# A change to a kernel

A Trainium2 kernel in raw Bass. Each change is traced through the code before it is run; then its result is given, and at the end why.

## The inputs

From the reference program:

~~~python
D_MODEL = 1024
BATCH = 1
SEQ = 1024
DEPTH = 1
D_MIX = D_MODEL
HEAD_DIM = 64
D_HYENA = D_MIX // 2
D_FOURIER = D_MIX - D_HYENA
N_HYENA_HEADS = D_HYENA // HEAD_DIM
N_FOURIER_GROUPS = D_FOURIER // HEAD_DIM
N_MIX_HEADS = N_HYENA_HEADS + N_FOURIER_GROUPS
D_IN_PROJ = 3 * D_HYENA + D_FOURIER
SHORT_CONV = 3
FILTER_EMB = 33
FILTER_BANDS = (FILTER_EMB - 1) // 2
FILTER_ORDER = 64
N_INNER_MLPS = 2
DECAY_FAST_PCT = 0.3
DECAY_SLOW_PCT = 1.5
DECAY_TARGET = 1e-2
N_GROUPS = 4
EXPERTS_PER_GROUP = 8
N_EXPERTS = N_GROUPS * EXPERTS_PER_GROUP
TOP_K = 2
D_EXPERT = D_MODEL // 2
MOE_BLOCK = 128
EPS = 1e-6
CHUNK = 64
BAND_CHUNKS = 9
ATTN_HEADS = 8
ATTN_WIDTH = ATTN_HEADS * HEAD_DIM
POOL_WINDOWS = (2, 4, 8, 16)
POOL_GROUPS = len(POOL_WINDOWS)
POOL_WIDTH = D_MODEL // 2
POOL_GROUP_DIM = POOL_WIDTH // POOL_GROUPS
MAX_REL_DIST = 256
N_REL = 2 * MAX_REL_DIST + 1
D_FF = 2816
CONV_WIDTH = 3
N_BRANCH = 2
_drawn_inputs = setup_inputs
def setup_inputs(seed=0):
    out = dict(first_inputs(seed))
    for name, value in second_inputs(seed + 1).items():
        if name != "x":
            out[name + "_2"] = value
    return out
def setup_inputs(seed=0):
    import zlib
    import numpy as np
    out = dict(_drawn_inputs(seed))
    spreads = {}
    factors = {'f_b_in': 3.695,
     'f_freq': 3.945,
     'b_group': 5.377,
     'b_router': 4.203,
     'b_gate_2': 8.0,
     'rel_bias_2': 6.346,
     'conv_b_2': 6.838}
    for name, (base, spread) in spreads.items():
        noise = np.random.default_rng([zlib.crc32(name.encode()), seed]).standard_normal(out[name].shape)
        drawn = base * np.exp(spread * noise) if base else spread * noise
        out[name] = jnp.asarray(drawn.astype(out[name].dtype))
    for name, factor in factors.items():
        out[name] = (out[name] * factor).astype(out[name].dtype)
    return out
~~~

## The kernel

This version passes the check below. Parts that the changes do not touch are left out, as marked.

~~~python
from contextlib import ExitStack, contextmanager
import numpy as np
import concourse.bass as bass
from concourse import mybir
ALU = mybir.AluOpType
ACT = mybir.ActivationFunctionType
AX_X = mybir.AxisListType.X
F32 = mybir.dt.float32
I32 = mybir.dt.int32
F32R = mybir.dt.float32r
P = 128
SEQ = 1024
D = 1024
TT = SEQ // P
KT = D // P
# ... lines 16 to 19 left out
HEAD = 64
# ... lines 21 to 27 left out
GROUPS = 4
PER_GROUP = 8
EXPERTS = GROUPS * PER_GROUP
D_EXPERT = 512
CAP = 88
OVER = 2 * SEQ // (CAP + 1)
FULL_BLOCKS = (SEQ + CAP - 1) // CAP
BLOCKS = EXPERTS + OVER
NOWHERE = 4 * SEQ
NL = GROUPS + EXPERTS
UNIT = 2 * D
OWN_SLOTS = 9
RAW_SLOTS = OWN_SLOTS + TT * D // UNIT
SPLIT_SLOTS = 4
def _units():
    order = [(0, i) for i in range(4)]
# ... lines 44 to 48 left out
UNITS = _units()
# ... lines 50 to 65 left out
FT = D_FF // P
# ... lines 67 to 81 left out
    at, n = COLS[name]
# ... lines 83 to 85 left out
    def __init__(self, sem):
        self.sem = sem
        self.n = 0
# ... lines 89 to 102 left out
    def __init__(self, nc, m, mem, name, slots, shape, raw, raw_in=None, first_raw=None, parts=None):
        self.nc = nc
        self.raw = raw
        self.first_raw = first_raw or raw
        self.high_part, self.rest_part = parts or [mem.enter_context(nc.sbuf_tensor(f"{name}_{part}", [P, slots] + shape, F32R))
                                                   for part in ("high", "rest")]
        self.raw_in = raw_in or [m.sem(f"{name}_raw_in{s}") for s in range(slots)]
        self.high_done = [m.sem(f"{name}_high_done{s}") for s in range(slots)]
        self.rest_done = [m.sem(f"{name}_rest_done{s}") for s in range(slots)]
        self.used = [m.sem(f"{name}_used{s}") for s in range(slots)]
    def place(self, s, use):
        return (self.first_raw if isinstance(use, int) and use == 0 else self.raw)[s]
    def load(self, engine, s, use, source, first=False):
        if not first:
            engine.wait_ge(self.rest_done[s], use)
        engine.dma_start(self.place(s, use), source).then_inc(self.raw_in[s], 16)
    def high(self, act, s, use, first=False):
        act.wait_ge(self.raw_in[s], (use + 1) * 16)
        if not first:
            act.wait_ge(self.used[s], use)
        self.nc.scalar.activation(self.high_part[:, s], self.place(s, use), ACT.Copy).then_inc(self.high_done[s], 1)
    def rest(self, dve, s, use):
        dve.wait_ge(self.high_done[s], use + 1)
        self.nc.vector.tensor_tensor(self.rest_part[:, s], self.place(s, use), self.high_part[:, s].bitcast(F32), ALU.subtract) \
            .then_inc(self.rest_done[s], 1)
# ... lines 128 to 133 left out
        def sb(part, shape):
            return mem.enter_context(nc.sbuf_tensor(f"{name}_{part}", shape, F32R))
        self.nc, self.xT, self.weight, self.raw, self.ps = nc, xT, weight, raw, ps
        self.w = sb("w_high", [P, KT, D]), sb("w_rest", [P, KT, D])
        self.x = sb("x_high", [P, 2, KT, P]), sb("x_rest", [P, 2, KT, P])
        self.raw_in = raw_in
# ... lines 140 to 144 left out
    def load(self, engine):
        for k in range(2, KT):
            engine.dma_start(self.raw[k], self.weight[k * P:(k + 1) * P, :]).then_inc(self.raw_in[k], 16)
# ... lines 148 to 163 left out
    def tile_product(self, pe, t, free, count, between=None):
# ... lines 165 to 182 left out
class Filter:
    def __init__(self, nc, m, mem):
# ... lines 185 to 188 left out
        self.w_in = mem.enter_context(nc.sbuf_tensor("f_w_in", [P, F_ORDER], F32))
# ... lines 190 to 210 left out
def project_first(nc, m, A, hT, filt):
    with ExitStack() as mem:
        sem = m.sem
        S = 2
        PAIRS = 3
# ... lines 216 to 218 left out
        ring = SplitRing(nc, m, mem, "proj_w", S, [KT, P], [m.res[:, s, :].rearrange("p (k c) -> p k c", k=KT) for s in range(S)])
        weights = A["w_in"][0].rearrange("(k p) n -> p k n", p=P)
# ... lines 221 to 228 left out
        scaled = m.zT[:, 0:2, :]
# ... lines 230 to 237 left out
        scaled_done = sem("norm1_scaled_done")
        turned = sem("norm1_turned")
        full_done = sem("norm1_full_done")
        high_done = sem("norm1_high_done")
# ... lines 242 to 497 left out
def transform_mixes(nc, m, A, filt):
    with ExitStack() as mem:
        def sb(name, shape, dt=F32):
            return mem.enter_context(nc.sbuf_tensor(name, shape, dt))
        sem = m.sem
# ... lines 503 to 514 left out
        V = flat.rearrange("p (g r f c) -> p g r f c", g=2, r=4, c=BANK)
# ... lines 516 to 745 left out
        def _(dve):
# ... lines 747 to 792 left out
            for f in range(2):
                filtered(f)
                filtered(f + 2)
                spread = V[:, :, :, f, :].rearrange("p g r c -> p (g r) c")
# ... lines 797 to 814 left out
def head_norm_route(nc, m, A):
    with ExitStack() as mem:
        def sb(name, shape, dt=F32):
            return mem.enter_context(nc.sbuf_tensor(name, shape, dt))
        sem = m.sem
        router = m.router
        NH = D // HEAD
        pick = sb("head_pick", [P, KT, NH])
        spread = sb("head_spread", [NH, KT, P])
# ... lines 824 to 834 left out
        norm_rstd = sb("norm2_rstd", [P, TT])
        raw = m.K[:].rearrange("p a b f c -> p (a b f c)").rearrange("p (n c) -> p n c", c=SEQ)
        scaled = raw[:, 0:2, :]
        hT = raw[:, 2:4, :].rearrange("p s (k c) -> p s k c", k=KT)
        squares = raw[:, 4, :]
        g_row = raw[:, 5, :]
        ps_w = mem.enter_context(nc.psum_tensor("w_out_ps", [P, 2, 2, BANK], F32))
        ps_t = mem.enter_context(nc.psum_tensor("norm2_ps", [P, 2, BANK], F32))
        ps_l = mem.enter_context(nc.psum_tensor("logit_ps", [P, BANK], F32))
        ps_m = mem.enter_context(nc.psum_tensor("head_mean_ps", [P, BANK], F32))
# ... lines 845 to 850 stand in the diff
        g_in = sem("norm2_gamma_in")
# ... lines 852 to 863 left out
        x_rest_done = sem("mix_rest_done")
        tile_done = sem("w_out_tile_done")
        added = sem("w_out_added")
# ... lines 867 to 869 left out
        scaled_done = sem("norm2_scaled_done")
        turned = sem("norm2_turned")
        hT_done = sem("norm2_hT_done")
# ... lines 873 to 878 stand in the diff
        @block.sync
        def _(sp):
            sp.dma_start(pick[:], A["head_pick"]).then_inc(tables_in, 16)
            sp.dma_start(spread[:], A["head_spread"]).then_inc(tables_in, 16)
# ... lines 883 to 891 stand in the diff
            for s in range(2):
# ... lines 893 to 895 left out
        def _(pool):
            nc.gpsimd.memset(router.w[:], 0.0).then_inc(router.blank, 1)
            for c in range(KT):
                if c >= 2:
# ... lines 900 to 905 stand in the diff
                for c in range(KT):
# ... lines 907 to 909 left out
            def across(h):
                pe.wait_ge(rstd_split, h + 1)
                for c in range(KT):
                    n = h * KT + c
                    if n >= 4:
                        pe.wait_ge(normed, n - 3)
# ... lines 916 to 922 stand in the diff
                if t >= 2:
                    pe.wait_ge(added, t - 1)
# ... lines 925 to 947 stand in the diff
                for k in range(KT):
                    last = nc.tensor.matmul(ps_m[H * (k % 2):H * (k % 2 + 1), 0:P], router.w[:, k, :], hT[:, t % 2, k, :],
                                            start=(k < 2), stop=(k >= KT - 2))
                last.then_inc(logitT_mm, 1)
            def logits(t):
                pe.wait_ge(logitT_kept, t + 1)
# ... lines 954 to 959 stand in the diff
            mean(0)
            mean(1)
            pe.wait_ge(spread_done, 1)
# ... lines 963 to 978 stand in the diff
            logits(TT - 1)
        @block.scalar
        def _(act):
            def weight_high(k):
                act.wait_ge(m.w_out_in[k], 16)
                nc.scalar.activation(w_high[:, k, :], raw[:, k, :], ACT.Copy).then_inc(w_high_done, 1)
# ... lines 985 to 999 left out
            def norm(t):
                act.wait_ge(added, t + 1)
                if t == 0:
                    act.wait_ge(w_rest_done, KT)
                else:
                    act.wait_ge(tile_squared, t)
                nc.scalar.activation(squares, m.res[:, t, :], ACT.Square, accum_out=sums[:, t:t + 1]).then_inc(tile_squared, 1)
                act.wait_ge(tile_squared, t + 1)
                nc.scalar.activation(rms[:, t:t + 1], sums[:, t:t + 1], ACT.Sqrt, bias=m.eps[:], scale=1.0 / D) \
                    .then_inc(tile_rms, 1)
            def keep(t):
                act.wait_ge(turned, t + 1)
                if t >= 2:
                    act.wait_ge(logitT_mm, t - 1)
                nc.scalar.activation(hT[:, t % 2, :, :].rearrange("p (b k) c -> p b (k c)", b=2), ps_t[:], ACT.Copy) \
                    .then_inc(hT_done, 1)
            def keep_logits(t):
                act.wait_ge(logitT_mm, t + 1)
                if t:
                    act.wait_ge(router.logit_mm, t)
                nc.scalar.activation(logitT[:], ps_m[:, 0:P], ACT.Copy).then_inc(logitT_kept, 1)
# ... lines 1021 to 1039 left out
            for t in range(TT):
                if t + 2 < TT:
# ... lines 1042 to 1052 stand in the diff
            def weight_rest(k):
                dve.wait_ge(w_high_done, k + 1)
                nc.vector.tensor_tensor(w_rest[:, k, :], raw[:, k, :], w_high[:, k, :].bitcast(F32), ALU.subtract) \
# ... lines 1056 to 1061 left out
            def head_normed(h):
                here = slice(h * BANK, (h + 1) * BANK)
                for c in range(KT):
                    dve.wait_ge(spread_mm, h * KT + c + 1)
                    nc.vector.scalar_tensor_tensor(out=m.mixT[:, c, here], in0=m.mixT[:, c, here],
                                                   scalar=col(m.params, "mix_g", c), in1=spread_banks[c % 4],
                                                   op0=ALU.mult, op1=ALU.mult).then_inc(normed, 1)
            def tile_rest(t):
                dve.wait_ge(x_high_done, t + 1)
                nc.vector.tensor_tensor(x_rest[:, t % 2, :, :], m.mixT[:, :, t * P:(t + 1) * P],
                                        x_high[:, t % 2, :, :].bitcast(F32), ALU.subtract).then_inc(x_rest_done, 1)
            def add(t):
                dve.wait_ge(tile_done, t + 1)
# ... lines 1075 to 1086 stand in the diff
                                               scalar=norm_rstd[:, t:t + 1],
                                               in1=g_row.rearrange("p (c k) -> p c k", k=KT), op0=ALU.mult,
                                               op1=ALU.mult).then_inc(scaled_done, 1)
            nc.vector.tensor_tensor(router_pick[:], m.ident[:, 0:NL], m.ident[:, P // 2:P // 2 + NL], ALU.add) \
# ... lines 1091 to 1099 left out
            head_rstd(1)
            tile_rest(1)
# ... lines 1102 to 1115 stand in the diff
        with nc.sbuf_tensor("mixT", [P, KT, SEQ], F32) as m.mixT:
            with nc.sbuf_tensor("zT", [P, HT, SEQ], F32) as m.zT:
                with nc.sbuf_tensor("hT1_high", [P, KT, SEQ], F32R) as high, \
                        nc.sbuf_tensor("hT1_rest", [P, KT, SEQ], F32R) as rest, ExitStack() as mem:
                    filt = Filter(nc, m, mem)
                    project_first(nc, m, A, (high, rest), filt)
                transform_mixes(nc, m, A, filt)
            head_norm_route(nc, m, A)
class Router:
    def __init__(self, nc, m, mem):
        def sb(name, shape, dt=F32):
            return mem.enter_context(nc.sbuf_tensor(name, shape, dt))
        self.b = sb("router_b", [P, NL])
        self.before = sb("before", [P, P])
# ... lines 1130 to 1133 left out
        self.logits = sb("logits", [P, TT, NL])
        self.loaded = m.sem("router_in")
        self.logit_mm = m.sem("logit_mm")
        self.blank = m.sem("router_w_blank")
    def load(self, sp, A):
        sp.wait_ge(self.blank, 1)
        sp.dma_start(self.w[:, :, 0:NL], A["w_router"].rearrange("(p k) n -> p k n", p=P)).then_inc(self.loaded, 16)
        sp.dma_start(self.b[:], A["b_router"].to_broadcast([P, NL])).then_inc(self.loaded, 16)
        sp.dma_start(self.before[:], A["before"]).then_inc(self.loaded, 16)
        sp.dma_start(self.idx[:], A["index_rows"].to_broadcast([P, 2, EXPERTS])).then_inc(self.loaded, 16)
# ... lines 1144 to 1169 stand in the diff
    def load(self, engine, n):
        if n >= RAW_SLOTS:
            engine.wait_ge(self.rest_done, n - RAW_SLOTS + 1)
        e, i = UNITS[n]
        engine.dma_start(self.place(n % RAW_SLOTS, i), self.source(e, i)).then_inc(self.raw_in[n % RAW_SLOTS], 16)
    def high(self, act, n):
        act.wait_ge(self.raw_in[n % RAW_SLOTS], 16 * (n // RAW_SLOTS + 1))
        if n >= SPLIT_SLOTS:
            act.wait_ge(self.used, n - SPLIT_SLOTS + 1)
        self.nc.scalar.activation(self.high_part[:, n % SPLIT_SLOTS, :], self.raw[n % RAW_SLOTS], ACT.Copy) \
            .then_inc(self.high_done, 1)
    def rest(self, dve, n):
        dve.wait_ge(self.high_done, n + 1)
        s = n % SPLIT_SLOTS
        self.nc.vector.tensor_tensor(self.rest_part[:, s, :], self.raw[n % RAW_SLOTS],
                                     self.high_part[:, s, :].bitcast(F32), ALU.subtract).then_inc(self.rest_done, 1)
    def parts(self, s, at):
        return self.high_part[:, s, at:at + BANK], self.rest_part[:, s, at:at + BANK]
class CombinedRows:
    def __init__(self, m):
        self.m = m
        self.tile_in = [m.sem(f"combined_in{t}") for t in range(TT)]
    def load(self, sp, t):
        sp.dma_start(self.m.res[:, t, :], self.m.mixed_dram[t * P:(t + 1) * P, :]).then_inc(self.tile_in[t], 16)
class Rows:
    SLOTS = 3
    def __init__(self, nc, m, mem):
        self.nc, self.m = nc, m
        self.data = mem.enter_context(nc.sbuf_tensor("rows", [CAP, self.SLOTS, D], F32))
        self.blank = m.sem("rows_blank")
        self.landed = [m.sem(f"rows_in{s}") for s in range(self.SLOTS)]
# ... lines 1201 to 1203 left out
def route(nc, m, A, router, weights, rows):
    with ExitStack() as mem:
        def sb(name, shape, dt=F32):
            return mem.enter_context(nc.sbuf_tensor(name, shape, dt))
        sem = m.sem
        before, idx, limits, ps = router.before, router.idx, router.limits, router.ps
        logits = router.logits
# ... lines 1211 to 1217 left out
        first = sb("first", [P, TT])
# ... lines 1219 to 1240 left out
        place = sb("place", [P, 2, TT])
# ... lines 1242 to 1255 left out
        gather_begun = sem("first_gather_begun")
        steps = Steps(sem("route_steps"))
# ... lines 1258 to 1264 stand in the diff
            pe.wait_ge(pairs_done, 1)
            nc.tensor.matmul(ps[:, 1, 0:(TT + 1) * EXPERTS], m.ones[:], earlier[:].rearrange("p t e -> p (t e)"),
# ... lines 1267 to 1408 left out
def experts(nc, m, A, weights, taken):
    with ExitStack() as mem:
        def sb(name, shape, dt=F32):
            return mem.enter_context(nc.sbuf_tensor(name, shape, dt))
        sem = m.sem
        S = 2
# ... lines 1415 to 1432 left out
        x_rest_done = sem("x_rest_done")
# ... lines 1434 to 1440 left out
        y_out = m.y_out
# ... lines 1442 to 1496 left out
        def _(sp):
# ... lines 1498 to 1502 left out
            def over(j):
                e = sp.value_load(m.over_table[0:1, bass.ds(j, 1)], min_val=0, max_val=EXPERTS - 1)
                sp.wait_ge(weights.rest_done, j * 6 + N_UNITS)
                for i in range(6):
                    if i >= 4:
                        source = weights.down[bass.ds(e, 1), :, 2 * (i - 4):2 * (i - 3), :].rearrange("o p f n -> p (o f) n")
                    else:
                        source = (weights.gate, weights.up)[i // 2][bass.ds(e, 1), :, (i % 2) * UNIT:(i % 2 + 1) * UNIT] \
# ... lines 1511 to 1523 left out
        def _(pool):
# ... lines 1525 to 1527 left out
            def store(b):
                pool.wait_ge(y_left, b + 1)
                pool.wait_ge(y_right, b + 1)
                if b:
                    pool.wait_ge(y_out[(b - 1) % S], 16 * ((b - 1) // S + 1))
                put_rows(pool, b % S, m.row_ids[:, b:b + 1])
            for b in range(1, R):
                taken.take(pool, b, m.row_ids[:, b:b + 1])
            count = over_count(pool)
            for b in range(EXPERTS):
# ... lines 1538 to 1545 stand in the diff
                pool.wait_ge(over_idx, j + 1)
                pool.sem_inc(waited_pool, 1)
# ... lines 1548 to 1554 left out
        def _(pe):
            def turn(b):
                pe.wait_ge(rows_in[b % R], 16 * (b // R + 1))
                if b:
                    pe.wait_ge(x_rest_done, b)
                turn_rows(pe, b % R)
# ... lines 1561 to 1672 left out
        def _(dve):
# ... lines 1674 to 1712 left out
            def over(j):
                dve.wait_ge(x_high_done, j + (EXPERTS + 1))
                x_rest_part(dve)
                for i in range(6):
# ... lines 1717 to 1720 left out
                    dve.wait_ge(weights.high_done, j * 6 + (N_UNITS + i + 1))
                    s = i % SPLIT_SLOTS
                    nc.vector.tensor_tensor(weights.rest_part[:, s, :], weights.raw[i],
                                            weights.high_part[:, s, :].bitcast(F32), ALU.subtract) \
                        .then_inc(weights.rest_done, 1)
                dve.wait_ge(hid_high_done, j + (EXPERTS + 1))
                hid_rest_part(dve)
                dve.wait_ge(weights.used, j * 6 + (N_UNITS + 6))
                dve.wait_ge(y_out[0], (j + EXPERTS // S) * 16)
                right(dve, 0, over_weight(j))
# ... lines 1731 to 1742 stand in the diff
def project_second(nc, m, A, hT):
    with ExitStack() as mem:
        sem = m.sem
        S = 4
        EARLY = 4
        own_raw = mem.enter_context(nc.sbuf_tensor("qkvu_raw", [P, 2, KT, P], F32))
        first_raw = [m.poolT[:, 2 + s, :].rearrange("p (k c) -> p k c", k=KT) for s in range(2)]
        parts = [nc.alloc_sbuf_tensor_at(f"qkvu_w_{part}", [P, S, KT, P], F32R, offset=place)
                 for part, place in (("high", m.ring_high_at), ("rest", m.v_at))]
        ring = SplitRing(nc, m, mem, "qkvu_w", S, [KT, P],
                         [m.res[:, s, :].rearrange("p (k c) -> p k c", k=KT) for s in range(2)] + [own_raw[:, s] for s in range(2)],
                         first_raw=first_raw + [own_raw[:, s] for s in range(2)], parts=parts)
        tile_in = m.combined_rows.tile_in
        scaled = m.poolT[:, 0:2, :]
# ... lines 1757 to 1767 left out
        scaled_done = sem("norm3_scaled_done")
        turned = sem("norm3_turned")
        high_done = sem("norm3_high_done")
# ... lines 1771 to 1775 left out
        place = m.res[:].rearrange("p t d -> p (t d)")
# ... lines 1777 to 1805 left out
        def ring_source(n):
            if n < len(tiles):
                kind, c = tiles[n]
                at = first_col[kind] + c * P
                return A["w_in_2"][0].rearrange("(k p) n -> p k n", p=P)[:, :, at:at + P]
            k = 2 * (n - len(tiles))
            return A["w_in_2"][0, k * P:(k + 2) * P, 2 * ATT:3 * ATT].rearrange("(k p) (b c) -> p k b c", p=P, c=P)
        @block.sync
# ... lines 1814 to 1825 stand in the diff
            sp.dma_start(edge[:], A["pool_edge"]).then_inc(small_in, 16)
            sp.dma_start(w_g[:], A["w_pool_group_2"][0].rearrange("g c d -> c g d")).then_inc(small_in, 16)
            for n in range(S, NW):
                s, use = n % S, n // S
                sp.wait_ge(ring.rest_done[s], use)
                if s < 2 and use == 1:
                    sp.wait_ge(kept[s], 16)
                if n < len(tiles):
                    sp.dma_start(ring.raw[s], ring_source(n)).then_inc(ring.raw_in[s], 16)
# ... lines 1835 to 1845 left out
        def _(pe):
# ... lines 1847 to 1859 left out
            QUARTERS = {3: (0, 0), 4: (0, 2), 5: (1, 0), 6: (1, 2)}
# ... lines 1861 to 1864 left out
            for t in range(TT):
# ... lines 1866 to 1871 left out
                if t in QUARTERS:
                    quarter, first = QUARTERS[t]
# ... lines 1874 to 1920 left out
        def _(act):
# ... lines 1922 to 1933 left out
            for t in range(TT + 2):
# ... lines 1935 to 1937 left out
                    square(0, t)
# ... lines 1939 to 1949 stand in the diff
                if kind != "g" and split < NW:
                    ring.high(act, split % S, split // S)
# ... lines 1952 to 1998 left out
        def _(dve):
# ... lines 2000 to 2017 left out
            def leave(t):
                dve.wait_ge(high_done, t + 1)
# ... lines 2020 to 2022 left out
            nc.vector.tensor_copy(gamma_cols.rearrange("p (k c) -> p k c", k=KT),
                                  m.params[:, at:at + KT].unsqueeze(2).to_broadcast([P, KT, P])).then_inc(cols_done, 1)
            for t in range(TT + 2):
                if t < TT:
                    final_norm(t)
                if 1 <= t <= TT:
# ... lines 2029 to 2036 stand in the diff
            last.then_inc(padded, 1)
            split, pooled_next = S, 0
            for j, (kind, c) in enumerate(jobs):
                if kind != "g":
                    if split < NW:
                        ring.rest(dve, split % S, split // S)
# ... lines 2043 to 2063 left out
def band_attention(nc, m, A):
    with ExitStack() as mem:
        def sb(name, shape, dt=F32):
            return mem.enter_context(nc.sbuf_tensor(name, shape, dt))
        sem = m.sem
# ... lines 2069 to 2077 left out
        spread = sb("inv_spread", [P, 2, 2, HEAD])
# ... lines 2079 to 2081 left out
        ps_o = mem.enter_context(nc.psum_tensor("att_ps", [P, BANK], F32))
# ... lines 2083 to 2086 left out
        turned = sem("prob_turned")
# ... lines 2088 to 2091 left out
        pv_mm = sem("pv_mm")
# ... lines 2093 to 2108 left out
        def _(pe):
# ... lines 2110 to 2123 left out
            def turn(n):
# ... lines 2125 to 2134 left out
            def values(n):
# ... lines 2136 to 2140 left out
                for j in range(nk):
                    for h in range(2):
                        head = (2 * c + h) * HEAD
                        nc.tensor.matmul(ps_o[HEAD * h:HEAD * (h + 1), 0:P],
# ... lines 2145 to 2152 stand in the diff
                if 1 <= n <= N:
                    turn(n - 1)
# ... lines 2155 to 2217 left out
        def sb(name, shape, dt=F32):
            return mem.enter_context(nc.sbuf_tensor(name, shape, dt))
        sem = m.sem
        S = 2
        place = [m.res[:, i, :] for i in range(TT)]
        ring = SplitRing(nc, m, mem, "gates_w", S, [KT, P], m.gates_raw, raw_in=m.gates_in)
# ... lines 2224 to 2231 left out
        data = (m.attT, m.poolT)
# ... lines 2233 to 2364 left out
        def sb(part, shape):
            return mem.enter_context(nc.sbuf_tensor(f"{name}_{part}", shape, F32))
        self.res = res
# ... lines 2368 to 2371 left out
        self.scaled = sb("scaled", [P, 2, D])
# ... lines 2373 to 2379 left out
        self.added = m.sem(f"{name}_added")
# ... lines 2381 to 2407 left out
        sem = m.sem
        norm = PostNorm(nc, m, mem, "mix_post", m.res)
        ps = mem.enter_context(nc.psum_tensor("w_o_ps", [P, 2, 2, BANK], F32))
        ps_t = mem.enter_context(nc.psum_tensor("norm4_ps", [P, 2, KT, P], F32))
        wide = WideProduct(nc, m, mem, "w_o", m.mixT, A["w_o_2"][0], raw, m.w_o_in, ps)
        sums, rms, rstd = (mem.enter_context(nc.sbuf_tensor(f"norm4_{part}", [P, TT], F32)) for part in ("sums", "rms", "rstd"))
        scaled = mem.enter_context(nc.sbuf_tensor("norm4_scaled", [P, 2, D], F32))
# ... lines 2415 to 2417 left out
        scaled_done = sem("norm4_scaled_done")
        turned = sem("norm4_turned")
        hT_done = sem("norm4_hT_done")
# ... lines 2421 to 2442 left out
            def turn(t):
                pe.wait_ge(scaled_done, t + 1)
                if t >= 2:
                    pe.wait_ge(hT_done, t - 1)
                for k in range(KT):
                    last = nc.tensor.transpose(ps_t[:, t % 2, k, :], scaled[:, t % 2, k * P:(k + 1) * P], m.ident[:])
                last.then_inc(turned, 1)
# ... lines 2450 to 2521 left out
    def __init__(self, nc, m, mem):
        self.nc, self.m = nc, m
        H = KT // 2
        self.mixed_at = nc.sbuf_base + -nc.sbuf_base % 32
        self.mixed_raw = mem.enter_context(nc.sbuf_tensor("mixed_blocks", [P, 3, H, BANK], F32))
        self.high_done = m.sem("blocks_high_done")
        self.rest_done = m.sem("blocks_rest_done")
    def add_parts(self, nc, mem):
        self.high_part = mem.enter_context(nc.sbuf_tensor("blocks_high", [P, 7, KT // 2, BANK], F32R))
        self.plain_rest = nc.alloc_sbuf_tensor_at("plain_blocks_rest", [P, KT, SEQ], F32R, offset=self.m.mix_at)
        self.mixed_rest = nc.alloc_sbuf_tensor_at("mixed_blocks_rest", [P, 3, KT // 2, BANK], F32R, offset=self.mixed_at)
# ... lines 2533 to 2542 left out
    def high(self, act, given):
        self.nc.scalar.activation(self.high_part[:, given], self.raw(given), ACT.Copy).then_inc(self.high_done, 1)
    def rest(self, dve, given):
        dve.wait_ge(self.high_done, given + 1)
        self.nc.vector.tensor_tensor(self.rest_part(given), self.raw(given), self.high_part[:, given].bitcast(F32),
                                     ALU.subtract).then_inc(self.rest_done, 1)
# ... lines 2549 to 2551 left out
    def __init__(self, nc, m, A):
        self.raw = m.res[:].rearrange("p t d -> p (t d)")[:, 0:4 * D] \
            .rearrange("p (u s h k c) -> p u s h k c", u=2, s=2, h=2, k=KT // 2)
        self.loaded = [m.sem(f"up_w_in{u}") for u in range(2)]
        self.source = A["w_up_2"][0].rearrange("(h k p) n -> p h k n", p=P, k=KT // 2)
    def load(self, sp, f):
        for s in range(2):
            at = s * D_FF + f * P
            for h in range(2):
                sp.dma_start(self.raw[:, f % 2, s, h], self.source[:, h, :, at:at + P]).then_inc(self.loaded[f % 2], 16)
def ffn_up(nc, m, A, blocks, up, pieces):
    with ExitStack() as mem:
        def sb(name, shape, dt=F32):
            return mem.enter_context(nc.sbuf_tensor(name, shape, dt))
        sem = m.sem
# ... lines 2567 to 2570 left out
        raw, w_in = up.raw, up.loaded
# ... lines 2572 to 2584 left out
        high_done = sem("up_operand_high_done")
        rest_done = sem("up_operand_rest_done")
        used = sem("up_operand_used")
# ... lines 2588 to 2617 left out
            def load(f):
                sp.wait_ge(rest_done, AT[f - 2, "P4"] + 1)
                sp.wait_ge(sums_done, 4 * (f - 1))
                up.load(sp, f)
# ... lines 2622 to 2717 left out
            def rest(f, name):
                n = AT[f, name] + AHEAD
                if n < len(PLAN):
                    rest_of(n)
# ... lines 2722 to 2775 left out
    def __init__(self, nc, m, A):
        self.m, self.source = m, A["w_down_2"]
        self.w_raw = [m.res[:, s, :] for s in range(self.SLOTS)]
        self.x_raw = [m.res[:, 4 + s // 2, s % 2 * BANK:(s % 2 + 1) * BANK] for s in range(self.SLOTS)]
        self.w_in = [m.sem(f"w_down_2_raw_in{s}") for s in range(self.SLOTS)]
        self.x_in = [m.sem(f"prod_in{s}") for s in range(self.SLOTS)]
    def load(self, sp, n):
        f, s, half = n % FT, n % self.SLOTS, n // FT
        sp.dma_start(self.x_raw[s], self.m.prod_dram[f, :, half * BANK:(half + 1) * BANK]).then_inc(self.x_in[s], 16)
        sp.dma_start(self.w_raw[s], self.source[0, f * P:(f + 1) * P, :]).then_inc(self.w_in[s], 16)
def ffn_down(nc, m, A, pieces):
    with ExitStack() as mem:
        sem = m.sem
        S = pieces.SLOTS
        QUAD = 4
        N = 2 * FT
        res = mem.enter_context(nc.sbuf_tensor("final_res", [P, TT, D], F32))
        ring = SplitRing(nc, m, mem, "w_down_2", S, [D], pieces.w_raw, raw_in=pieces.w_in)
# ... lines 2794 to 2796 left out
        norm = PostNorm(nc, m, mem, "ffn_post", res)
        ps = mem.enter_context(nc.psum_tensor("down_ps", [P, QUAD, 2, BANK], F32))
        x_high_done = sem("prod_high_done")
        x_rest_done = sem("prod_rest_done")
# ... lines 2801 to 2914 left out
def second_block(nc, m, A, section):
# ... lines 2916 to 2918 left out
    with ExitStack() as mem:
        mem.enter_context(nc.sbuf_tensor("mixT2_room", [P, KT, SEQ], F32))
        m.mixT = m.mixT2
        with ExitStack() as mem2:
            def sb(name, shape, dt=F32):
                return mem2.enter_context(nc.sbuf_tensor(name, shape, dt))
# ... lines 2925 to 2931 left out
            with nc.sbuf_tensor("v", [P, TT, ATT], F32) as m.v:
                m.ring_high_at = nc.sbuf_base + -nc.sbuf_base % 32
                with nc.sbuf_tensor("qkvu_w_room", [P, 4, KT, P], F32):
# ... lines 2935 to 2964 left out
class Shared:
    def __init__(self, nc, ctx):
        def sb(name, shape, dt=F32):
            return ctx.enter_context(nc.sbuf_tensor(name, shape, dt))
        self.sem = nc.alloc_semaphore
        self.params = sb("params", [P, N_COLS])
        self.ident = sb("ident", [P, P])
# ... lines 2972 to 2975 left out
        self.res_at = nc.sbuf_base + -nc.sbuf_base % 32
        self.res = sb("res", [P, TT, D])
        self.eps_set = self.sem("eps_set")
        self.over_table = sb("over_table", [1, OVER + 1], I32)
        self.y_out = [self.sem(f"y_stored{s}") for s in range(2)]
        self.bias_copied = self.sem("bias_copied")
# ... lines 2982 to 2987 stand in the diff
        whole, made = self.sem, []
        def sem(name):
            made.append(nc.alloc_semaphore(name))
            return made[-1]
        self.sem = sem
        yield
        self.sem = whole
# ... lines 2995 to 3023 left out
    before = np.triu(np.ones((P, P)), 1)
# ... lines 3025 to 3059 left out
    arrays, A = {}, {}
    for name, a in _laid_out(inputs).items():
        arrays[f"in_{name}_dram"] = a
        A[name] = nc.dram_tensor(f"in_{name}_dram", a.shape, mybir.dt.from_np(a.dtype), kind="ExternalInput").ap()
# ... lines 3064 to 3067 left out
~~~

## The check

Each version is built for the chip and then run in the instruction-level simulator with its race detector on. The run must end, and the outputs must be finite and agree with the reference within bounds. A version can fail by a data race, a semaphore race, a deadlock, NaN or inf, wrong values, a read of memory that it has not written, or a refusal by the build. The simulator fills memory that was never written with NaN and refuses most reads of bytes that still belong to an earlier tile. The race detector takes semaphore waits and drains, with what follows from them, as order. Queue order serves between TensorE's matmuls and transposes, except in the row-tile case below; on another engine it does not order a compute instruction's write after an earlier compute instruction's read, whatever the distance. It also counts as data races, when nothing orders them, two engines on one PSUM bank and 32-partition quadrant, reads included; two matmuls from different row tiles of one tiling mode into one bank and quadrant; and two Pool instructions in which different Q7 cores both read or both write the same 16 partitions, the cores being counted from each operand's start partition. A wait on an engine's compute instruction covers its earlier compute instructions. Most reads of SBUF or PSUM bytes last written under another tensor's name are refused, padding included.

## Change 1, to the kernel above

~~~diff
--- before.py
+++ after.py
@@ -845,6 +845,7 @@
         logitT = sb("logitT", [P, P])
         router.w = sb("router_w", [P, KT, P // 2])
         router_pick = sb("router_pick", [P, NL])
+        g_col = sb("norm2_g_col", [P, KT])
         means = (ps_m, ps_l)
         spread_banks = (ps_t[:, 0, :], ps_t[:, 1, :], ps_w[:, 1, 0, :], ps_w[:, 1, 1, :])
         tables_in = sem("head_tables_in")
@@ -873,6 +874,9 @@
         logitT_mm = sem("logitT_mm")
         logitT_kept = sem("logitT_kept")
         pick_done = sem("router_pick_done")
+        g_col_in = sem("norm2_g_col_in")
+        router_scaled = sem("router_w_scaled")
+        logit_out = sem("logits_out")
         stored = [sem(f"norm2_stored{i}") for i in range(2)]
         res_stored = sem("mixed_residual_stored")
         block = mem.enter_context(nc.Block())
@@ -883,9 +887,18 @@
             for t in range(TT):
                 sp.dma_start(m.res[:, t, :], A["x"][0, t * P:(t + 1) * P, :]).then_inc(m.x_in, 16)
             router.load(sp, A)
+            sp.dma_start(g_col[:], A["norm2_g"].rearrange("o (p k) -> p (o k)", p=P)).then_inc(g_col_in, 16)
             sp.wait_ge(w_rest_done, KT)
             sp.dma_start(g_row, A["norm2_g"].to_broadcast([P, D])).then_inc(g_in, 16)
+            experts = ExpertSources(A)
+            sp.dma_start(raw[:, 6:8, :].rearrange("p n c -> p (n c)"), experts.source(0, 0)).then_inc(m.expert_raw_in[0], 16)
             for t in range(TT):
+                if t == TT - 2:
+                    sp.wait_ge(x_rest_done, TT)
+                    for i in range(1, 5):
+                        place = m.mixT[:, 2 * (i - 1):2 * i, :]
+                        sp.dma_start(place if i >= 4 else place.rearrange("p n c -> p (n c)"), experts.source(0, i)) \
+                            .then_inc(m.expert_raw_in[i], 16)
                 sp.wait_ge(scaled_done, t + 1)
                 sp.dma_start(m.hn_dram[t * P:(t + 1) * P, :], scaled[:, t % 2, :]).then_inc(stored[t % 2], 16)
                 sp.dma_start(m.mixed_dram[t * P:(t + 1) * P, :], m.res[:, t, :]).then_inc(res_stored, 16)
@@ -900,6 +913,10 @@
                     pool.wait_ge(mean_mm[1], c - 1)
                 nc.gpsimd.tensor_tensor(sq[:, 2 + c % 2, :], m.mixT[:, c, BANK:SEQ], m.mixT[:, c, BANK:SEQ], ALU.mult) \
                     .then_inc(squared[1], 1)
+            pool.wait_ge(router.loaded, 112)
+            pool.wait_ge(g_col_in, 16)
+            nc.gpsimd.tensor_tensor(router.w[:, :, 0:NL], router.w[:, :, 0:NL],
+                                    g_col[:].unsqueeze(2).to_broadcast([P, KT, NL]), ALU.mult).then_inc(router_scaled, 1)
         @block.tensor
         def _(pe):
             def mean(h):
@@ -916,7 +933,7 @@
                     nc.tensor.matmul(spread_banks[c % 4], spread_r[:, c, :], rstd_high[:], start=True, stop=False)
                     nc.tensor.matmul(spread_banks[c % 4], spread_r[:, c, :], rstd_rest[:], start=False, stop=True) \
                         .then_inc(spread_mm, 1)
-            def tile_product(t):
+            def tile_product(t, between=None):
                 pe.wait_ge(x_rest_done, t + 1)
                 if t == 1:
                     pe.wait_ge(normed, 2 * KT)
@@ -925,23 +942,25 @@
                 for k in range(KT):
                     if t == 0:
                         pe.wait_ge(w_rest_done, k + 1)
+                    elif k == KT // 2:
+                        turn(t - 1)
                     for half in range(2):
                         cols = slice(half * BANK, (half + 1) * BANK)
                         last = product(nc, ps_w[:, t % 2, half, :], (x_high[:, t % 2, k, :], x_rest[:, t % 2, k, :]),
                                        (w_high[:, k, cols], w_rest[:, k, cols]), start=(k == 0), stop=(k == KT - 1))
                 last.then_inc(tile_done, 1)
             def turn(t):
-                pe.wait_ge(scaled_done, t + 1)
+                pe.wait_ge(added, t + 1)
                 if t:
                     pe.wait_ge(hT_done, t)
                 for k in range(KT):
-                    last = nc.tensor.transpose(ps_t[:, k // 4, k % 4 * P:(k % 4 + 1) * P], scaled[:, t % 2, k * P:(k + 1) * P],
-                                               m.ident[:])
+                    last = nc.tensor.transpose(ps_t[:, k // 4, k % 4 * P:(k % 4 + 1) * P], m.res[:, t, k:D:KT], m.ident[:])
                 last.then_inc(turned, 1)
             def logits_across(t):
                 pe.wait_ge(hT_done, t + 1)
                 if t == 0:
                     pe.wait_ge(rms_done, 1)
+                    pe.wait_ge(router_scaled, 1)
                 else:
                     pe.wait_ge(logitT_kept, t)
                 H = P // 2
@@ -954,6 +973,8 @@
                 if t == 0:
                     pe.wait_ge(pick_done, 1)
                     pe.wait_ge(rms_done, 2)
+                else:
+                    pe.wait_ge(logit_out, t)
                 nc.tensor.matmul(ps_l[:, t * NL:(t + 1) * NL], logitT[:], router_pick[:], start=True, stop=True) \
                     .then_inc(router.logit_mm, 1)
             pe.wait_ge(tables_in, 32)
@@ -963,16 +984,11 @@
             across(0)
             tile_product(0)
             across(1)
-            pe.wait_ge(router.loaded, 112)
             for t in range(1, TT):
                 tile_product(t)
-                if t >= 3:
-                    logits(t - 3)
-                turn(t - 1)
                 if t >= 2:
-                    logits_across(t - 2)
-            logits(TT - 3)
-            logits_across(TT - 2)
+                    logits(t - 2)
+                logits_across(t - 1)
             turn(TT - 1)
             logits(TT - 2)
             logits_across(TT - 1)
@@ -1042,11 +1058,9 @@
                     tile_high(t + 2)
                 norm(t)
                 if t:
-                    keep(t - 1)
-                if t >= 2:
-                    keep_logits(t - 2)
-            keep_logits(TT - 2)
-            keep(TT - 1)
+                    keep_logits(t - 1)
+                if t < TT - 1:
+                    keep(t)
             keep_logits(TT - 1)
         @block.vector
         def _(dve):
@@ -1075,12 +1089,14 @@
                 nc.vector.tensor_tensor(m.res[:, t, :].rearrange("p (h c) -> p h c", h=2),
                                         m.res[:, t, :].rearrange("p (h c) -> p h c", h=2),
                                         ps_w[:, t % 2, :, :], ALU.add).then_inc(added, 1)
-            def norm(t):
+            def reciprocal_root(t):
                 dve.wait_ge(tile_rms, t + 1)
                 nc.vector.reciprocal(norm_rstd[:, t:t + 1], rms[:, t:t + 1]).then_inc(tile_rstd, 1)
                 dve.wait_ge(tile_rstd, t + 1)
+            def norm(t):
+                if t < TT - 1:
+                    reciprocal_root(t)
                 if t >= 2:
-                    dve.wait_ge(turned, t - 1)
                     dve.wait_ge(stored[t % 2], 16 * (t // 2))
                 nc.vector.scalar_tensor_tensor(out=scaled[:, t % 2, :].rearrange("p (k c) -> p c k", k=KT),
                                                in0=m.res[:, t, :].rearrange("p (c k) -> p c k", k=KT),
@@ -1102,14 +1118,30 @@
             head_normed(1)
             dve.wait_ge(m.x_in, 16 * TT)
             dve.wait_ge(g_in, 16)
+            def take_logits(t):
+                dve.wait_ge(router.logit_mm, t + 1)
+                nc.vector.scalar_tensor_tensor(out=router.logits[:, t, :], in0=ps_l[:, t * NL:(t + 1) * NL],
+                                               scalar=norm_rstd[:, t:t + 1], in1=router.b[:], op0=ALU.mult,
+                                               op1=ALU.add).then_inc(logit_out, 1)
+            def keep_last():
+                dve.wait_ge(turned, TT)
+                dve.wait_ge(logitT_mm, TT - 2)
+                t = TT - 1
+                nc.vector.tensor_copy(hT[:, t % 2, :, :].rearrange("p (b k) c -> p b (k c)", b=2), ps_t[:]).then_inc(hT_done, 1)
             for t in range(TT):
+                if t == 2:
+                    dve.wait_ge(router.loaded, 112)
                 add(t)
+                if t >= 2:
+                    take_logits(t - 2)
                 if t + 2 < TT:
                     tile_rest(t + 2)
+                if t == TT - 1:
+                    keep_last()
+                    reciprocal_root(t)
+                    take_logits(t - 1)
                 norm(t)
-            dve.wait_ge(router.logit_mm, TT)
-            nc.vector.tensor_tensor(router.logits[:], ps_l[:, 0:TT * NL].rearrange("p (t n) -> p t n", t=TT),
-                                    router.b[:].unsqueeze(1).to_broadcast([P, TT, NL]), ALU.add)
+            take_logits(TT - 1)
 def first_mixer(nc, m, A):
     m.w_out_in = [m.sem(f"w_out_in{k}") for k in range(KT)]
     with nc.sbuf_tensor("K", [P, 2, 2, JT, BANK], F32) as m.K:
@@ -1144,26 +1176,31 @@
         sp.dma_start(self.limits[:], A["limits"].to_broadcast([P, FULL_BLOCKS - 1])).then_inc(self.loaded, 16)
         sp.dma_start(self.count[:], A["count_row"].to_broadcast([P, CAP])).then_inc(self.loaded, 16)
         sp.dma_start(self.tokens[:], A["token_ids"]).then_inc(self.loaded, 16)
-class ExpertWeights:
-    def __init__(self, nc, m, mem, A):
-        self.nc = nc
-        own = mem.enter_context(nc.sbuf_tensor("expert_raw", [P, OWN_SLOTS, UNIT], F32))
-        lent = m.res[:].rearrange("p (s h) d -> p s (h d)", h=UNIT // D)
-        self.raw = [own[:, s, :] for s in range(OWN_SLOTS)] + [lent[:, s, :] for s in range(RAW_SLOTS - OWN_SLOTS)]
-        self.raw_in = [m.sem(f"expert_raw_in{s}") for s in range(RAW_SLOTS)]
-        self.high_done = m.sem("expert_high_done")
-        self.rest_done = m.sem("expert_rest_done")
-        self.used = m.sem("expert_unit_used")
+class ExpertSources:
+    def __init__(self, A):
         self.gate = A["w_gate"][0].rearrange("e (p k) n -> e p (k n)", p=P)
         self.up = A["w_up"][0].rearrange("e (p k) n -> e p (k n)", p=P)
         self.down = A["w_down"][0].rearrange("e (f p) n -> e p f n", p=P)
-    def add_parts(self, nc, mem):
-        self.high_part = mem.enter_context(nc.sbuf_tensor("expert_high", [P, SPLIT_SLOTS, UNIT], F32R))
-        self.rest_part = mem.enter_context(nc.sbuf_tensor("expert_rest", [P, SPLIT_SLOTS, UNIT], F32R))
     def source(self, e, i):
         if i >= 4:
             return self.down[e, :, 2 * (i - 4):2 * (i - 3), :]
         return (self.gate, self.up)[i // 2][e, :, (i % 2) * UNIT:(i % 2 + 1) * UNIT]
+class ExpertWeights(ExpertSources):
+    FIRST = (3, 4, 5, 6, 7)
+    def __init__(self, nc, m, mem, A):
+        super().__init__(A)
+        self.nc = nc
+        own = mem.enter_context(nc.sbuf_tensor("expert_raw", [P, OWN_SLOTS, UNIT], F32))
+        order = self.FIRST + tuple(s for s in range(OWN_SLOTS) if s not in self.FIRST)
+        lent = m.res[:].rearrange("p (s h) d -> p s (h d)", h=UNIT // D)
+        self.raw = [own[:, s, :] for s in order] + [lent[:, s, :] for s in range(RAW_SLOTS - OWN_SLOTS)]
+        self.raw_in = m.expert_raw_in
+        self.high_done = m.sem("expert_high_done")
+        self.rest_done = m.sem("expert_rest_done")
+        self.used = m.sem("expert_unit_used")
+    def add_parts(self, nc, mem):
+        self.high_part = mem.enter_context(nc.sbuf_tensor("expert_high", [P, SPLIT_SLOTS, UNIT], F32R))
+        self.rest_part = mem.enter_context(nc.sbuf_tensor("expert_rest", [P, SPLIT_SLOTS, UNIT], F32R))
     def place(self, s, i):
         place = self.raw[s]
         return place.rearrange("p (f n) -> p f n", n=D) if i >= 4 else place
@@ -1258,7 +1295,7 @@
         block = mem.enter_context(nc.Block())
         @block.sync
         def _(sp):
-            for n in range(RAW_SLOTS):
+            for n in range(len(weights.FIRST), RAW_SLOTS):
                 weights.load(sp, n)
         @block.tensor
         def _(pe):
@@ -1538,8 +1575,8 @@
                 if b + R < EXPERTS:
                     gather(b + R)
                 store(b)
-            pool.wait_ge(y_out[1], 16 * (EXPERTS // S))
             def over(j):
+                pool.wait_ge(y_out[1], 16 * (EXPERTS // S))
                 pool.wait_ge(x_turned, j + EXPERTS)
                 pool.wait_ge(y_out[0], (j + EXPERTS // S) * 16)
                 nc.gpsimd.tensor_copy(idx[:], m.row_ids[:, bass.ds(j + EXPERTS, 1)]).then_inc(over_idx, 1)
@@ -1731,12 +1768,12 @@
             over_blocks(dve, count, over)
 def mixture(nc, m, A):
     with ExitStack() as mem:
-        m.row_ids = mem.enter_context(nc.sbuf_tensor("row_ids", [CAP, BLOCKS], I32))
-        m.row_w = mem.enter_context(nc.sbuf_tensor("row_weights", [CAP, BLOCKS], F32))
         with ExitStack() as places:
             weights = ExpertWeights(nc, m, places, A)
             weights.add_parts(nc, places)
             rows = Rows(nc, m, places)
+            m.row_ids = places.enter_context(nc.sbuf_tensor("row_ids", [CAP, BLOCKS], I32))
+            m.row_w = places.enter_context(nc.sbuf_tensor("row_weights", [CAP, BLOCKS], F32))
             with nc.psum_tensor("route_ps", [P, 2, BANK], F32) as m.router.ps:
                 route(nc, m, A, m.router, weights, rows)
             experts(nc, m, A, weights, rows)
@@ -1814,12 +1851,10 @@
         def _(sp):
             sp.dma_start(final_row, A["final_g"].to_broadcast([P, D])).then_inc(final_in, 16)
             m.combined_rows.load(sp, 2)
-            ring.load(sp, 0, 0, ring_source(0), first=True)
-            for n in range(1, EARLY):
-                m.combined_rows.load(sp, n + 2)
+            for n in range(EARLY):
+                m.combined_rows.load(sp, n + 3)
                 ring.load(sp, n, 0, ring_source(n), first=True)
-            for t in range(EARLY + 2, TT):
-                m.combined_rows.load(sp, t)
+            m.combined_rows.load(sp, TT - 1)
             for t in range(TT):
                 sp.wait_ge(normed, t + 1)
                 sp.dma_start(m.res_dram[t * P:(t + 1) * P, :], m.res[:, t, :]).then_inc(kept[t] if t < 2 else others_kept, 16)
@@ -1939,11 +1974,11 @@
                 if 1 <= t <= TT:
                     act.wait_ge(squared[0], min(t + 1, TT))
                     square(1, t - 1)
-                if t < EARLY:
-                    ring.high(act, t, 0, first=True)
                 if t >= 2:
                     act.wait_ge(turned, t - 1)
                     nc.scalar.activation(tile_of(hT[0], t - 2), turn_ps(t - 2), ACT.Copy).then_inc(high_done, 1)
+                if 1 <= t <= EARLY:
+                    ring.high(act, t - 1, 0, first=True)
             split = S
             for j, (kind, c) in enumerate(jobs):
                 job_done(act, j)
@@ -2029,8 +2064,8 @@
                     next_norm(t - 1)
                 if t >= 2:
                     leave(t - 2)
-                if 1 <= t <= EARLY:
-                    ring.rest(dve, t - 1, 0)
+                if 2 <= t <= EARLY + 1:
+                    ring.rest(dve, t - 2, 0)
             dve.wait_ge(others_kept, 16 * (TT - 2))
             for a in (u, sums):
                 last = nc.vector.memset(a[:, :, 0:PAD], 0.0)
@@ -2145,8 +2180,8 @@
                                          m.v[:, i + 1 - nk + j, head:head + HEAD], probT[:, n % 2, h * nk + j, :],
                                          start=(j == 0), stop=(j == nk - 1))
                 pe.wait_ge(spread_done, n + 1)
-                nc.tensor.matmul(ps_o[:, P:2 * P], spread[:, n % 2, :, :].rearrange("p h d -> p (h d)"), m.ident[:],
-                                 start=True, stop=True).then_inc(pv_mm, 1)
+                nc.tensor.transpose(ps_o[:, P:2 * P], spread[:, n % 2, :, :].rearrange("p h d -> p (h d)"), m.ident[:]) \
+                    .then_inc(pv_mm, 1)
             for n in range(N + 2):
                 if n < N:
                     scores(n)
@@ -2982,6 +3017,7 @@
         self.masked = self.sem("bias_masked")
         self.top_done = self.sem("top_done")
         self.x_in = self.sem("x_in")
+        self.expert_raw_in = [self.sem(f"expert_raw_in{s}") for s in range(RAW_SLOTS)]
         self.consts_set = self.sem("consts_set")
     @contextmanager
     def section(self, nc):
~~~

### Trace

1. Hunks in order.
- `g_col` [P, KT], and semaphores `g_col_in`, `router_scaled`, `logit_out`.
- SP loads `g_col`, loads unit 0 of expert 0 into `raw[:, 6:8, :]` (tensor `K`), and at t = 6 loads units 1 to 4 into `m.mixT`.
- Pool multiplies `router.w` by `g_col`.
- PE: `turn(t - 1)` moves inside `tile_product(t)` and reads `m.res`; `logits` waits `logit_out`; the loop is reordered and the `router.loaded` wait leaves PE.
- ACT: `keep`/`keep_logits` reordered, `keep(TT - 1)` dropped.
- DVE: `reciprocal_root`, `take_logits`, `keep_last`.
- `ExpertWeights` gains `FIRST` and a slot permutation, with `raw_in` taken from `m`; `route` loads start at n = 5.
- Pool's `y_out[1]` wait moves into `over`; `row_ids`/`row_w` are allocated after the weights.
- `project_second`: load, high and rest order shifted. `band_attention`: matmul by identity becomes a transpose. `Shared` gains `expert_raw_in`.

2. Router scaling. Is `router.w` complete when Pool multiplies it? `router.load` issues w, b, before, idx, limits, count and tokens: 7 × 16 = 112, and Pool waits `router.loaded, 112` and `g_col_in, 16`. `router.w` was blanked by Pool's memset, and SP waits `blank` before its DMA. `logits_across(0)` now waits `router_scaled, 1`, which implies the loads. Both layouts use d = p·KT + k, and `m.res[:, t, k:D:KT]` puts column p·8 + k on partition p after the transpose. Gamma in the weight and rstd in `take_logits` give the same product as before.

3. PE/ACT/DVE order, first trips.
- PE t = 1: `tile_product(1)` waits `normed` 16, then `turn(0)` waits `added` 1; the `ps_t` banks are free of the spread products. `logits_across(0)` waits `hT_done` 1, from ACT `keep(0)`.
- PE t = 2: needs `x_rest_done` 3, from DVE trip 0. `turn(1)` waits `added` 2 and `hT_done` 1. `logits(0)` waits `logitT_kept` 1, from ACT trip 1 `keep_logits(0)`, whose `logitT_mm` 1 came in PE trip 1. `logits_across(1)` waits `hT_done` 2.
- DVE trip 2: `add(2)` waits `tile_done` 3, then `take_logits(0)` waits `logit_mm` 1, which PE issues after tile 2 without needing DVE trip 2. No cycle.

4. Middle trip, t = 4. PE tile 4 needs `x_rest_done` 5 (DVE trip 2). `logits(2)` waits `logit_out` 2 (DVE trip 3, `take_logits(1)`) and `logitT_kept` 3 (ACT trip 3). `take_logits(1)` needs `logits(1)` from PE trip 3, already behind. The `ps_l` bank therefore alternates strictly: PE writes t after `logit_out` = t, DVE reads t after `logit_mm` = t + 1. There is no bank conflict.

5. Last trip. ACT does `keep` 0 to 6, giving `hT_done` 7; `turn(7)` waits 7. DVE `keep_last` waits `turned` 8, which follows, so the eighth increment by another engine is ordered after the seven. It writes hT slot 1, last read by `logits_across(5)`: `logitT_mm` 6 = `TT - 2`. It needs `turn(7)`, which waits `added` 8, issued just before it on DVE. `logits_across(6)` precedes `turn(7)` on PE and needs `hT_done` 7 and `logitT_kept` 6, both available. `reciprocal_root(7)` precedes `take_logits(6)` and `norm(7)`, and `norm_rstd` for 6 was covered by a `tile_rstd` wait in trip 6. Closed.

6. Dropped `turned` wait in DVE `norm`: it guarded PE's read of `scaled`. PE no longer reads `scaled`; the remaining reader, SP's store, is covered by `stored[t % 2]`.

7. Early expert DMAs: do they overwrite live data? `raw[:, 6:8]` was read by `weight_high` and `weight_rest`; SP waits `w_rest_done, KT`, and `rest` waits `w_high_done`. `scaled` (0:2), `hT` (2:4), `squares` (4) and `g_row` (5) lie elsewhere. `mixT` is last read by `tile_rest(7)` and `tile_high(7)`; SP waits `x_rest_done, TT`, reached in DVE trip 5, before SP's t = 6 matters to it. DVE trip 6 needs `stored[0]` 48, from stores 0, 2 and 4, already issued. No race and no hang.

8. Who reads those units afterwards, and under which tensor? SP wrote unit 0 through `raw`, a view of `m.K`, the tensor named `"K"`, and units 1 to 4 through `m.mixT`, named `"mixT"`. `mixture` then allocates `own = mem.enter_context(nc.sbuf_tensor("expert_raw", [P, OWN_SLOTS, UNIT], F32))`, and `order` starts with slots 3 to 7. `route` now runs `for n in range(len(weights.FIRST), RAW_SLOTS)`, so n = 0 to 4 are never loaded through `expert_raw`.

9. The intended address match: a unit is 2048 × 4 = 8 KiB, so slot 3 starts 24 KiB into `expert_raw`. `raw[:, 6:8]` starts 6 × 4 KiB = 24 KiB into `K`, and slots 4 to 7 would be the 32 KiB of `mixT`. So the bytes plausibly coincide; the printed lines do not fix the base.

10. The read itself: `high(act, 0)` waits `raw_in[0]` 16, met by the DMA into `K`, then runs `activation(self.high_part[:, 0], self.raw[0], ACT.Copy)` with `raw[0] = own[:, 3, :]` of `expert_raw`. Those bytes were last written as `K`; the check refuses most reads of bytes last written under another tensor's name. Is there any write under `expert_raw` before it? The printed `load` is the only loader of first-use units and skips 0 to 4. Is there a shared handle that keeps the name? The new code uses plain `sbuf_tensor`, unlike `alloc_sbuf_tensor_at` views whose writer and reader are the same tensor. If the addresses did not coincide, slot 3 would hold other stale bytes and the refusal would stand. Units 1 to 4 meet the same with `mixT`.

11. Remaining places. `ring.high` runs for 0 to 3 at t = 1 to 4 and `ring.rest` for 0 to 3 at t = 2 to 5, each behind its own wait. Combined loads cover 2, then 3 to 6, then 7; tiles 0 and 1 are loaded in lines left out, as before. The transpose takes F32 in and F32 PSUM out, with the same operands. Where `over` never runs, the `y_out[1]` wait on Pool is gone; the later readers' waits are left out, and they come after step 10 anyway. `row_ids` is used in the printed lines only inside `route` and `experts`.

12. Weighing: the reordering of the norm and router work closes on its semaphores. The hand-over of raw expert units from `K` and `mixT` to `expert_raw` is ordered in time but crosses tensor names, and ACT's first split reads it on every schedule. The forecast is a refused read of another tile's data at `high(act, 0)`.

Verdict before the run: it reads memory that it has not written, or goes out of bounds (chance of passing: 8 in 100).

### Result

The version read memory that it had not written, or went out of bounds.

~~~text
RuntimeError: Attempt to read data for sbuf tensor expert_raw (id: 62) accessed memory that's potentially conflicting with
  - K (line 1147, 
~~~

## Trying a fix

Steps 8 to 10 found this fault. The message's reader is "expert_raw (id: 62)", whose slot 3 is `raw[0]`; its "line 1147" belongs to K, the tensor that the unit 0 DMA names. The message is cut after that number. One handle must serve writer and reader, for mixT's units too.

~~~diff
--- before.py
+++ after.py
@@ -892,11 +892,11 @@
             sp.dma_start(g_row, A["norm2_g"].to_broadcast([P, D])).then_inc(g_in, 16)
             experts = ExpertSources(A)
-            sp.dma_start(raw[:, 6:8, :].rearrange("p n c -> p (n c)"), experts.source(0, 0)).then_inc(m.expert_raw_in[0], 16)
+            sp.dma_start(m.expert_own[:, ExpertWeights.FIRST[0], :], experts.source(0, 0)).then_inc(m.expert_raw_in[0], 16)
             for t in range(TT):
                 if t == TT - 2:
                     sp.wait_ge(x_rest_done, TT)
                     for i in range(1, 5):
-                        place = m.mixT[:, 2 * (i - 1):2 * i, :]
-                        sp.dma_start(place if i >= 4 else place.rearrange("p n c -> p (n c)"), experts.source(0, i)) \
+                        place = m.expert_own[:, ExpertWeights.FIRST[i], :]
+                        sp.dma_start(place.rearrange("p (f n) -> p f n", n=D) if i >= 4 else place, experts.source(0, i)) \
                             .then_inc(m.expert_raw_in[i], 16)
                 sp.wait_ge(scaled_done, t + 1)
@@ -1145,4 +1145,5 @@
 def first_mixer(nc, m, A):
     m.w_out_in = [m.sem(f"w_out_in{k}") for k in range(KT)]
+    expert_at = nc.sbuf_base + -nc.sbuf_base % 32
     with nc.sbuf_tensor("K", [P, 2, 2, JT, BANK], F32) as m.K:
         with nc.sbuf_tensor("mixT", [P, KT, SEQ], F32) as m.mixT:
@@ -1153,4 +1154,5 @@
                     project_first(nc, m, A, (high, rest), filt)
                 transform_mixes(nc, m, A, filt)
+            m.expert_own = nc.alloc_sbuf_tensor_at("expert_raw", [P, OWN_SLOTS, UNIT], F32, offset=expert_at)
             head_norm_route(nc, m, A)
 class Router:
@@ -1191,5 +1193,6 @@
         super().__init__(A)
         self.nc = nc
-        own = mem.enter_context(nc.sbuf_tensor("expert_raw", [P, OWN_SLOTS, UNIT], F32))
+        mem.enter_context(nc.sbuf_tensor("expert_raw_room", [P, OWN_SLOTS, UNIT], F32))
+        own = m.expert_own
         order = self.FIRST + tuple(s for s in range(OWN_SLOTS) if s not in self.FIRST)
         lent = m.res[:].rearrange("p (s h) d -> p s (h d)", h=UNIT // D)
~~~

All writes and reads of the nine own slots now go through one handle at K's base; the new room only reserves its 72 KiB, as `qkvu_w_room` does. The early units land on the same bytes as before if mixT directly follows the 32 KiB of K, after their last reads. The risk is that K and the room likely share a base only through left-out lines, and that a later fault was hidden. The order found in steps 3 to 7 makes a pass more likely than not. Chance of passing: 80 in 100.

The patched version gave wrong values.

~~~text
output 0 (1, 1024, 1024): relative error 3.944e-02 (under 2e-2 is asked for); farthest at (0, 33, 462): -0.39025652408599854 for -1.957323670387268
~~~

### A second try, on top of the first

The refusal is gone and a fault that it hid now shows: output 0 is off by 3.944e-02, farthest at token 33. `load` and `high` go by unit number n, and `load` takes its expert and part from `UNITS[n]`. The early DMAs instead assume that units 1 to 4 are `(0, i)`. `_units` prints `order = [(0, i) for i in range(4)]`, which vouches for n = 0 to 3 only; lines 44 to 48 are left out. Unit 4 is likely a part of expert 1, while `experts.source(0, i)` with i = 4 fetches expert 0's down rows. One expert would then compute with a wrong block, and its tokens would be off. A repair can take source and shape from `UNITS`, at the change's own DMA, since `route` skips n = 4.

~~~diff
--- before.py
+++ after.py
@@ -896,8 +896,9 @@
                 if t == TT - 2:
                     sp.wait_ge(x_rest_done, TT)
-                    for i in range(1, 5):
-                        place = m.expert_own[:, ExpertWeights.FIRST[i], :]
-                        sp.dma_start(place.rearrange("p (f n) -> p f n", n=D) if i >= 4 else place, experts.source(0, i)) \
-                            .then_inc(m.expert_raw_in[i], 16)
+                    for n in range(1, len(ExpertWeights.FIRST)):
+                        e, i = UNITS[n]
+                        place = m.expert_own[:, ExpertWeights.FIRST[n], :]
+                        sp.dma_start(place.rearrange("p (f n) -> p f n", n=D) if i >= 4 else place, experts.source(e, i)) \
+                            .then_inc(m.expert_raw_in[n], 16)
                 sp.wait_ge(scaled_done, t + 1)
                 sp.dma_start(m.hn_dram[t * P:(t + 1) * P, :], scaled[:, t % 2, :]).then_inc(stored[t % 2], 16)
~~~

Each early slot now receives exactly the unit that `load` would have put there, with the same shape rule, so n = 4 agrees with its consumer whatever the left-out lines hold. Semaphores, bytes and order stay as they were. The weak point is that the order of `UNITS` is inferred: if unit 4 is already `(0, 4)`, the patch changes nothing and the wrong values come from elsewhere, such as a routing choice near a tie. Chance of passing: 62 in 100.

The patched version passed the check.

The pass confirms both hunks together: the shared handle and the source taken from `UNITS`. If the left-out lines keep the printed start of `order`, the second try changed the load for n = 4 alone, so `UNITS[4]` is not `(0, 4)`. That it belongs to expert 1 was a guess at left-out lines and stays unproven. The patch cures the name fault for the check and the wrong source outright. It adds no wait and keeps every early load; it was not run on a chip.

## Why change 1 failed

Two rules decide the case. The first comes from the check: most reads of bytes last written under another tensor's name are refused. Before the change, `route` loaded every first-use unit through the same handle that `high` and `rest` read.

The second is that an early load has to bring exactly what the load it replaces would have brought. Before the change, `e, i = UNITS[n]` in `load` chose expert and part for every n. The change took `(0, i)` instead, which the printed start of `_units` supports for n = 0 to 3 only. At n = 4 the source was another unit's data, and finite wrong values followed once the refusal was gone.

For the first fault the repair mends the naming only: the wait on `raw_in[0]` already ordered the load before the copy. As `expert_raw` starts where `K` did, likely by the left-out lines, a chip, which keeps no tensor names, would read the bytes that the early loads wrote (not run). The source at n = 4 is a separate fault, in the data loaded.

On a chip. Only the checker objects to the name fault; by the code and the pages no harm to the result on a chip follows from it (not run).

The trace in hindsight. Step 10 decided the first run, resting on step 8. Recounted: 24 KiB, `x_rest_done` 8 in DVE trip 5, `stored[0]` 48, `logitT_mm` 6 and 7 × 16 = 112 all hold.

Step 9 left the base open. The refusal shows that the tensors overlap, and the patched version, whose handle starts at `K`'s base and whose room is reserved in `mixture`, passes. No run tested the `mixT` half alone.

Steps 1 and 8 took the loads of units 1 to 4 as given, without holding `experts.source(0, i)` against `UNITS`, whose fifth entry is not printed. The wrong values of the first try came from there. Step 11 rested partly on lines left out; the patched version keeps those places as they were.

To carry over. When a change prefetches data into dead tensors for a later tensor at the same address, check that the writer and the reader use one tensor handle, and that the early loads name the same units as the loop they replace.
